# A change to a kernel

A Trainium2 kernel in raw Bass. Each change is traced through the code before it is run; then its result is given, and at the end why.

## The inputs

From the reference program:

~~~python
D_MODEL = 1024
BATCH = 1
SEQ = 512
DEPTH = 2
DEC_BATCH = 1
DEC_SEQ = 64
PAST_LEN = 512
F32 = jnp.float32
CHUNK = 64
N_EVEN = (DEPTH + 1) // 2
N_ODD = DEPTH // 2
EPS = 1e-6
A_HEADS = 4
A_DK = D_MODEL // A_HEADS
A_DV = D_MODEL // A_HEADS
A_QK = A_HEADS * A_DK
A_W = A_HEADS * A_DV
B_HEADS = 4
B_DK = D_MODEL // B_HEADS
B_DV = D_MODEL // B_HEADS
B_QK = B_HEADS * B_DK
B_W = B_HEADS * B_DV
ROPE_BASE = 10000.0
C_HEADS = 4
C_DK = D_MODEL // 2 // C_HEADS
C_DV = D_MODEL // C_HEADS
C_QK = C_HEADS * C_DK
C_W = C_HEADS * C_DV
C_RANK = 16
C_TAU = 16.0
D_DK = 128
D_DV = 128
D_HEADS = D_MODEL // D_DK
D_QK = D_HEADS * D_DK
D_W = D_HEADS * D_DV
CONV_W = 4
CONV_CH = 2 * D_QK + D_W
EVEN_IN = 2 * A_QK + 2 * A_W + 2 * B_QK + B_W + A_W + B_W + 2 * A_HEADS
ODD_IN = 2 * C_QK + C_W + C_RANK + 2 * D_QK + D_W + 2 * D_HEADS + C_W + D_W
kernel_name = 'hybrid_stream_mlstm_ret_gla_gdn'
~~~

The reference program's inputs, by name, type and shape:

~~~text
x_prompt: float32 [1, 512, 1024]
x_sample: float32 [1, 64, 1024]
c_prompt: float32 [1, 1024]
c_sample: float32 [1, 1024]
state_mlstm_C: float32 [1, 1, 4, 256, 256]
state_mlstm_n: float32 [1, 1, 4, 256]
state_mlstm_m: float32 [1, 1, 4]
state_ret: float32 [1, 1, 4, 256, 256]
state_gla: float32 [1, 1, 4, 128, 256]
state_gdn: float32 [1, 1, 8, 128, 128]
cache_gdn_conv: float32 [1, 1, 3, 3072]
w_ada: float32 [2, 1024, 3072]
b_ada: float32 [2, 3072]
g_pre: float32 [2, 1024]
g_post: float32 [2, 1024]
w_in_even: float32 [1, 1024, 9224]
b_if_even: float32 [1, 8]
g_head_even: float32 [1, 2048]
w_out_even: float32 [1, 2048, 1024]
w_in_odd: float32 [1, 1024, 7200]
w_a2: float32 [1, 16, 512]
b_a2: float32 [1, 512]
conv_w: float32 [1, 4, 3072]
a_log: float32 [1, 8]
dt_bias: float32 [1, 8]
g_head_odd: float32 [1, 2048]
w_out_odd: float32 [1, 2048, 1024]
~~~

## The kernel

This version passes the check below. Parts that the changes do not touch are left out, as marked.

~~~python
from contextlib import ExitStack
import numpy as np
import concourse.bass as bass
from concourse import mybir
F32 = mybir.dt.float32
F32R = mybir.dt.float32r
U32 = mybir.dt.uint32
ACT = mybir.ActivationFunctionType
ALU = mybir.AluOpType
AX = mybir.AxisListType
P = 128
D = 1024
# ... lines 13 to 17 left out
T = PT + 1
PAD = 2
EPS = 1e-6
NEG = -1e30
EVEN_H, GLA_H, GDN_H = 4, 4, 8
# ... lines 23 to 62 left out
        self.sem, self.per, self.first = sem, per, first
    def done(self, turn, k):
        return self.sem, turn * self.per + (self.first + k + 1)
# ... lines 66 to 138 left out
class Front:
    def __init__(self, nc, ph, M, IN, ada_at):
# ... lines 141 to 155 left out
        self.ss, self.ms, self.rs = sb("x_ss", [P, T]), sb("x_ms", [P, T]), sb("x_rs", [P, T])
# ... lines 157 to 191 left out
    def act(self, act, high_qk):
# ... lines 193 to 209 left out
        for t in range(T):
# ... lines 211 to 214 left out
            act.activation(self.junk[0:R, :], self.x[0:R, t, :], ACT.Square, accum_out=self.ss[0:R, t:t + 1]).then_inc(self.sq.sem, 1)
# ... lines 216 to 241 left out
    def pool(self, pool):
# ... lines 243 to 245 left out
        for t in range(T):
            R = rows(t)
            pool.wait_ge(*self.sq.done(0, t))
            pool.tensor_scalar(self.ms[0:R, t:t + 1], self.ss[0:R, t:t + 1], 1.0 / D, EPS, ALU.mult, ALU.add).then_inc(self.mean.sem, 1)
            pool.wait_ge(*self.mean.done(0, t))
            pool.tensor_tensor(self.rs[0:R, t:t + 1], self.ms[0:R, t:t + 1], M.c("half", R), ALU.pow).then_inc(self.rstd.sem, 1)
# ... lines 252 to 366 left out
class MemoryGates:
    def __init__(self, ph, M, IN, OUT, front):
# ... lines 369 to 375 left out
        self.loaded, self.taken, self.cleared = s("gate_rows_loaded", 16 * 3), s("gate_rows_taken", 4), s("gate_cleared", 2)
        self.S = {n: s("gate_ls_" + n) for n in ("abs", "exp", "plus", "log")}
# ... lines 378 to 409 left out
    def dve_abs(self, dve):
        dve.memset(self.mprev[:, 0:1], 0.0).then_inc(self.cleared.sem, 1)
        dve.memset(self.col[:], 0.0).then_inc(self.cleared.sem, 1)
# ... lines 413 to 433 left out
    def dve_rows(self, dve):
# ... lines 435 to 437 left out
        dve.wait_ge(*self.cleared.done(0, 0))
# ... lines 439 to 465 left out
    def dve_columns(self, dve):
        M, H, bank, col, bro, arg = self.M, EVEN_H, self.M["ps"][5], self.col, self.bro, self.arg
        dve.wait_ge(*self.cols_psum.done(0, 0))
        dve.wait_ge(*self.cleared.done(0, 1))
# ... lines 470 to 579 left out
class DeltaGates:
    def __init__(self, nc, ph, M, IN):
        sb, sig, H = ph.sb, ph.counter, GDN_H
# ... lines 583 to 589 left out
        (self.taken, self.abs_ready, self.exp_ready, self.exp_a, self.plus_ready, self.log_ready, self.rows_ready, self.cols_psum,
         self.args_ready, self.exps, self.beta, self.cleared) = (OneShot(nc, ph, "gate_" + n) for n in (
# ... lines 592 to 603 left out
    def dve_abs(self, dve):
        gi = self.gi[:]
        dve.wait_ge(self.taken.sem, 1)
        dve.memset(self.col[:], 0.0).then_inc(self.cleared.sem, 1)
# ... lines 608 to 649 left out
    def dve_columns(self, dve):
        M, H, bank, col, bro, arg = self.M, self.H, self.M["ps"][5], self.col, self.bro, self.arg
        dve.wait_ge(self.cols_psum.sem, 1)
        dve.wait_ge(self.cleared.sem, 1)
# ... lines 654 to 673 left out
        self.sem = nc.alloc_semaphore(f"{ph.name}_{name}")
        ph.counters.append(self)
def heads(nc, M, IN, OUT, kind):
# ... lines 677 to 695 left out
    with Phase(nc, M, {"A": "mlstm", "B": "retention", "C": "gla"}[kind], first=1) as ph:
        sb, sig = ph.sb, ph.counter
# ... lines 698 to 732 left out
        if kind == "A":
            E, arg = sb("E", [P, P]), sb("E_arg", [P, P])
            logit_ready, decay_ready = sig("logit_ready", T), sig("decay_ready", T)
# ... lines 736 to 739 left out
        if kind == "C":
# ... lines 741 to 746 left out
            wal = sig("w_a2_loaded", 16)
            Lg = {n: sig("ls_" + n) for n in ("abs", "exp", "plus", "log")}
            ls_psum, ls_copied = sig("ls_psum", 2), sig("ls_copied", 2)
            shifted, exps, eend_ready = sig("b_shifted"), sig("b_exps", 2), sig("block_exps")
            sc_ready, nS_ready = sig("state_scaled_ready", PT), led("state_new_ready", T)
        first = FirstLoads(ph, M, IN, {"A": "retention", "B": "output0", "C": "gdn"}[kind])
        NC = (NG + DV) // P
        after = {"A": (0, 2, 4, 5, 6, 7), "B": (0, 2, 4, 6), "C": (-1, -1, 0, 2)}[kind]
        wql = [sig(f"w_qk_loaded{i}", 16 * CT // 2) for i in range(2)]
        wvl = [sig(f"w_v_loaded{i}", 16 * len(range(i, NC, VS))) for i in range(VS)]
        qk_high, qk_low, v_high, v_low = sig("w_qk_split_high", CT), sig("w_qk_split_low", CT), sig("w_v_split_high", NC), led("w_v_split_low", NC)
        sl = sig("state_loaded", 32 if kind == "A" else 16)
        p_st, s_st = led("prompt_state_stored", 32 if kind == "A" else 16), led("sample_state_stored", 32 if kind == "A" else 16)
        qk_psum, qk_copied, qk_ready = sig("qk_psum", NP, lead=NP), led("qk_copied", NP), sig("qk_ready")
        filled, cleared = sig("filled"), sig("cleared", 2)
        gates_psum, tanh_done, scores_psum, scores_ready, nums_psum, squared, mean_ready, rstd_ready = (sig(n, T) for n in (
# ... lines 763 to 767 left out
        v_half, gates_half, gates_summed = sig("sample_v_half"), sig("sample_gates_half"), sig("sample_gates_summed")
        if kind == "A":
            den, hg_ready = sig("den_step", 4 * T), led("h_gated_ready", T)
        NL = {"A": 0, "B": 11, "C": 4}[kind]
        lk = sig("vector_step", NL)
# ... lines 773 to 806 left out
        with nc.Block() as block:
# ... lines 808 to 877 left out
            def _(pool):
# ... lines 879 to 881 left out
                with pool.Fori(0, H) as h:
                    for t in range(T):
# ... lines 884 to 886 left out
                        pool.tensor_scalar(sm[0:R, 4:5], sm[0:R, 3:4], ms_scale, EPS, ALU.mult, ALU.add).then_inc(mean_ready.sem, 1)
                        pool.wait_ge(*mean_ready.done(h, t))
                        pool.tensor_tensor(sm[0:R, 5:6], sm[0:R, 4:5], M.c("half", R), ALU.pow).then_inc(rstd_ready.sem, 1)
# ... lines 890 to 1156 left out
            def _(dve):
                dve.memset(v_sample[:], 0.0).then_inc(cleared.sem, 1)
                if kind != "A":
                    dve.memset(qk[:, :, TOK:], 0.0).then_inc(cleared.sem, 1)
                if kind == "A":
                    dve.memset(v[:, DV:NV], 1.0).then_inc(filled.sem, 1)
                    dve.wait_ge(*cleared.done(0, 0))
# ... lines 1164 to 1375 left out
                            if later and tt == PT - 1:
                                later.dve_take(dve, h)
                            for d in range(2):
                                last = dve.tensor_scalar(M["gT"][:, bass.ds(h * 2 + (g_row + d), 1), cols(tt)].rearrange("p a t -> p (a t)"),
                                                         PS[7][:, d * P:d * P + rows(tt)], M["vec"][:, bass.ds(h * 2 + (g_col + d), 1)],
                                                         None, ALU.mult)
                            last.then_inc(gT_copied.sem, 1)
                            if later and tt == PT - 1 and ahead is None:
                                later.dve_finish(dve, h)
                        if t in (1, 2):
                            low_qk(dve, ahead, t - 1)
                            if ahead is None and kind in "AC":
                                qk_slot_free(dve, H, t - 1)
                                first.dve_split(dve, qkl, qkh, t - 1)
                        if later and t == 0:
                            later_step(h)
                        if kind == "C" and gates and t < PT - 1:
                            (chain.dve_abs, chain.dve_plus, chain.dve_decay)[t](dve)
                        if kind == "C" and t < 2 and isinstance(h, int) and h == 1:
                            (chain.dve_rows, chain.dve_ends)[t](dve)
                    if kind != "C" or ahead is not None:
                        link.close()
                if kind == "A":
                    front.dve(dve, lambda ct: low_qk(dve, 0, ct))
                    dve.memset(qk[:, :, TOK:], 0.0).then_inc(cleared.sem, 1)
                elif kind == "B":
                    dve.sem_inc(qk_low.sem, 2)
                else:
                    for ct in range(2):
                        low_qk(dve, 0, ct)
                if lead:
                    turn(0, 1, True)
                if kind == "C":
                    turn(1, 2)
                    chain.dve_beta(dve)
                with dve.Fori(2 if kind == "C" else lead, H - 1) as h:
                    turn(h, h + 1)
                turn(H - 1, None)
def gdn_heads(nc, M, IN, OUT):
    H = GDN_H
    NL = len(LEVELS)
    W = 3 + SEQ + 3 + DEC
    C = W - 3
    S0 = SEQ + 3
    PS = M["ps"]
    w_in = IN["w_in_odd"][0].rearrange("(k p) n -> p k n", p=P)
    sec = [2 * D + RANK + i * D for i in range(3)] + [6 * D + RANK + 2 * H]
    TB = (4, 6, 2, 3, 5)
    LEVEL_FILL = ((38, 39, 40, 42, 43, 45), (45, 46, 47, 48, 49, 50), (50, 50, 51, 51, 52))
    END_FILL = ((52, 54, 55), (55, 57, 58), (58, 59, 60), (60, 61, 62), (62, 63, 64))
    def conv_cols(t):
        return slice(t * P, (t + 1) * P) if t < PT else slice(S0, S0 + DEC + PAD)
    with Phase(nc, M, "gdn", first=1) as ph:
        sb, sig = ph.sb, ph.counter
        place = M["x"][:].rearrange("p t d -> p (t d)")
        wraw = place[:, 0:4 * D].rearrange("p (a k c) -> p a k c", a=4, k=KT)
        wh, wl = M["w_high"], M["w_low"]
        pj, cvs, thc = sb("pre_conv", [P, 3, W]), sb("conv", [P, 3, C + PAD]), sb("tanh_conv", [P, 3, C])
        cv = cvs[:, :, 0:C]
        tk = sb("qkv_tokens", [P, T, 3, P])
        sqs = thc[:].rearrange("p a b -> p (a b)")[:, 0:T * 2 * P].rearrange("p (t a d) -> p t a d", t=T, a=2)
        kn, qn, kbe, kg, bv = (sb(n, [P, T, P]) for n in ("k_norm", "q_norm", "k_beta_decay", "k_end", "v_beta"))
        ss, ms, rn, mh = (sb(n, [P, T, 2]) for n in ("ss2", "ms2", "rn2", "minus_half"))
        sc = sb("scales", [P, 4, T])
        kT, qT = sb("kT", [P, TOK + PAD]), sb("qT", [P, TOK + PAD])
        E = sb("E", [P, 2, TOK])
        AT, atT = sb("AT", [P, TOK]), sb("attnT", [P, TOK + PAD])
        XX, Q = sb("X_and_XT", [P, 2, TOK + PAD]), sb("Q", [P, TOK + PAD])
        X, XT = XX[:, 0, :], XX[:, 1, :]
        wN = Q
        ML = sb("A_level", [P, 2, TOK + PAD])
        u, o_a, o_even, o_odd, g, sqj = (place[:, 4 * D + i * P:4 * D + (i + 1) * P] for i in range(6))
        o = (o_even, o_odd)
        zr, tz = (x[:].rearrange("p t d -> p (t d)")[:, 0:TOK] for x in (kn, qn))
        zs = sb("z_silu", [P, TOK])
        sm = sb("small", [P, 2, 4])
        St = [M["gates"][:, 0, i * P:(i + 1) * P] for i in range(2)]
        newc = M["gates"][:, 1, 0:144].rearrange("p (i c) -> p i c", i=2)
        cr = pj[0:72, 0, 0:2 * P].rearrange("p (i c) -> p i c", i=2)
        names = {"w_loaded0": 16, "w_loaded1": 16, "w_loaded2": 16, "w_loaded3": 16, "state_loaded": 16, "prompt_stored": 16,
# ... lines 1456 to 1462 stand in the diff
                 "YY_psum": 2 * NL, "XT_ready": 2 * NL, "X_psum": 2 * (NL - 1), "X_copied": 2 * (NL - 1), "sample_XT": 1, "w_psum": 1, "w_copied": 1, "kv_scaled": 1, "kg_scaled": 1, "bv_scaled": 1,
                 "u_psum": T, "u_copied": T, "o_psum": T, "o_copied": T, "o_ready": PT, "squared": T, "mean_ready": T, "rstd_ready": T,
                 "state_psum": T, "state_ready": T, "g_ready": T, "gT_psum": T, "gT_copied": T}
        names.update({"w_split_high": 4, "w_split_low": 4})
        led = {n: 1 for n in (
            "proj_copied", "cache_saved", "z_ready", "ss_ready", "tok_psum", "kq_psum", "attn_ready", "kv_scaled", "kg_scaled", "prompt_stored",
            "sample_stored", "state_ready", "u_copied", "o_psum", "o_copied", "o_ready", "g_ready", "gT_psum")}
        led.update(proj_psum=8, gT_copied=T)
        s = {n: sig(n, k, lead=led.get(n, 0)) for n, k in names.items()}
        first = FirstLoads(ph, M, IN, "output1")
        cleared = sig("cleared")
        cacheT_psum, cacheT_copied, cache_stored = sig("cache_psum", 2), sig("cache_copied", 2), sig("cache_stored", 32)
        def tiles(x, t):
            return x[0:rows(t), t * P:t * P + rows(t)]
        def stationary(x, t):
            n = array_rows(t)
            return x[0:n, t * P:t * P + n]
        def moving(x, t):
            return x[0:array_rows(t), t * P:t * P + rows(t)]
        def bank(n, t, width=DEC):
            return PS[n[0]][:, t * P:(t + 1) * P] if t < PT else PS[5][0:DEC + PAD, n[1]:n[1] + width]
        def blocks(x):
            return x.rearrange("p (t c) -> p t c", t=PT)
        def each_block(c):
            return c.rearrange("p (a c) -> p a c", a=1).broadcast_to([P, PT, P])
        N, Z, Y = Q, X, XT
        def group(i, sample=True):
            return ((0, 1), (2, 3) + ((PT,) if sample else ()))[i]
        def even_bank(t, n=DEC, width=DEC):
            return PS[2 + 4 * (t // 2)][:, t % 2 * P:(t % 2 + 1) * P] if t < PT else PS[6][0:n, 2 * P:2 * P + width]
        def odd_bank(t, n=DEC):
            return PS[3 + t // 2][:, t % 2 * P:(t % 2 + 1) * P] if t < PT else PS[5][0:n, 0:DEC]
        def half(i):
            return slice(2 * i * P, 2 * (i + 1) * P)
        def project(pe, h, a, b):
            for i in range(a, b) if h is not None else ():
                n, k = divmod(i, KT)
                ct, half = divmod(n, 2)
                if k == 0:
                    if half == 0:
                        pe.wait_ge(*s["w_split_low"].done(h, ct))
                    pe.wait_ge(*(s["proj_copied"].done(h, n - 2) if n >= 2 else s["proj_copied"].before(h, 0)))
                to = slice(half * HALF, (half + 1) * HALF)
                last = split_matmul(pe, PS[half][:, 0:HALF], (wh[:, ct % 2, k, :], wl[:, ct % 2, k, :]),
                                    (M["hT_high"][:, k, to], M["hT_low"][:, k, to]), k == 0, k == KT - 1)
                if k == KT - 1:
                    last.then_inc(s["proj_psum"].sem, 1)
        def slot_free(eng, h, ct):
            if ct >= 2:
                eng.wait_ge(*s["proj_psum"].done(h, 2 * (ct - 2) + 1))
            else:
                eng.wait_ge(*s["proj_psum"].done(h - 1, 2 * (ct + 2) + 1))
        def high(act, h, ct):
            if h is None:
                return
            act.wait_ge(*s[f"w_loaded{ct}"].done(h, 15))
            slot_free(act, h, ct)
            act.activation(wh[:, ct % 2], wraw[:, ct], ACT.Copy).then_inc(s["w_split_high"].sem, 1)
        def low(dve, h, ct):
            if h is None:
                return
            dve.wait_ge(*s["w_split_high"].done(h, ct))
            slot_free(dve, h, ct)
            dve.tensor_tensor(wl[:, ct % 2], wraw[:, ct], wh[:, ct % 2].bitcast(F32), ALU.subtract).then_inc(s["w_split_low"].sem, 1)
        def take_projection(act, h, n):
            if h is None:
                return
            ct, half = divmod(n, 2)
            if n == 0:
                act.wait_ge(*s["cache_saved"].before(h, 0))
            if n == 6:
                act.wait_ge(*s["z_ready"].before(h, 0))
                act.wait_ge(*s["kq_psum"].before(h, 0))
            act.wait_ge(*s["proj_psum"].done(h, n))
            if ct == 3:
                act.activation(zr[:, half * HALF:(half + 1) * HALF], PS[half][:, 0:HALF], ACT.Copy).then_inc(s["proj_copied"].sem, 1)
            elif half == 0:
                act.activation(pj[:, ct, 3:3 + HALF], PS[0][:, 0:HALF], ACT.Copy).then_inc(s["proj_copied"].sem, 1)
            else:
                act.activation(pj[:, ct, 3 + HALF:3 + SEQ], PS[1][:, 0:SEQ - HALF], ACT.Copy)
                act.activation(pj[:, ct, 6 + SEQ:W], PS[1][:, SEQ - HALF:HALF], ACT.Copy).then_inc(s["proj_copied"].sem, 1)
        def tanh_conv(act, h, ct):
            if h is None:
                return
            act.wait_ge(*s["conv_ready"].done(h, ct))
            if ct == 0:
                act.wait_ge(*s["ss_ready"].before(h, 0))
            act.activation(thc[:, ct, :], cv[:, ct, :], ACT.Tanh, scale=0.5).then_inc(s["tanh_conv"].sem, 1)
        def tanh_z(act, h):
            if h is None:
                return
            act.wait_ge(*s["proj_copied"].done(h, 7))
            act.activation(tz, zr, ACT.Tanh, scale=0.5).then_inc(s["tanh_z"].sem, 1)
        def convolve(dve, h, ct, j0=0, j1=4):
            if h is None:
                return
            if ct == 0 and j0 == 0:
                dve.wait_ge(*s["cache_saved"].before(h, 0))
                dve.wait_ge(*s["tok_psum"].before(h, 0))
# ... lines 1562 to 1595 left out
        def pe_turn(pe, h, ahead, previous):
# ... lines 1597 to 1599 left out
            def turn_tokens(t):
                for i in range(3):
                    last = pe.transpose(PS[TB[t]][0:array_rows(t), i * P:(i + 1) * P], cvs[:, i, conv_cols(t)], M.c("ident", P, P))
                last.then_inc(s["tok_psum"].sem, 1)
# ... lines 1604 to 1623 left out
            pe.wait_ge(*s["tok_copied"].done(h, T - 1))
# ... lines 1625 to 1686 left out
            pe.wait_ge(*s["kv_scaled"].done(h, 0))
            for t in range(T):
# ... lines 1689 to 1694 left out
                last = pe.matmul(out, kbe[0:array_rows(t), t, :], moving(XT, t), start=True, stop=True)
# ... lines 1696 to 1725 left out
        def act_turn(act, h, ahead, second):
            for t in range(T):
# ... lines 1728 to 1730 left out
                act.wait_ge(*s["tok_psum"].done(h, t))
                act.activation(tk[0:R, t, :, :], PS[TB[t]][0:R, 0:3 * P].rearrange("p (a d) -> p a d", a=3), ACT.Copy
                               ).then_inc(s["tok_copied"].sem, 1)
            act.wait_ge(*s["tok_copied"].done(h, T - 1))
            act.wait_ge(*s["silu_ready"].done(h, 2))
            act.activation(sqs, tk[:, :, 0:2, :], ACT.Square).then_inc(s["tok_squared"].sem, 1)
# ... lines 1737 to 1750 left out
            take_projection(act, ahead, 2)
            take_projection(act, ahead, 3)
            act.wait_ge(*s["X1_psum"].done(h, 0))
            act.activation(X[:, 0:SEQ], PS[4][:, :], ACT.Copy)
            act.activation(X[0:DEC, SEQ:TOK], PS[5][0:DEC, 0:DEC], ACT.Copy).then_inc(s["X1_copied"].sem, 1)
            for n in range(NL):
                for i in range(2):
                    act.wait_ge(*s["N_psum"].done(h, 2 * n + i))
                    last = act.activation(N[:, half(i)], PS[2 + 4 * i][:, 0:2 * P], ACT.Copy)
                    if i:
                        last = act.activation(N[0:DEC, SEQ:TOK], even_bank(PT), ACT.Copy)
                    last.then_inc(s["N_copied"].sem, 1)
                for i in range(2):
                    act.wait_ge(*s["Z_psum"].done(h, 2 * n + i))
                    last = act.activation(Z[:, half(i)], PS[3 + i][:, 0:2 * P], ACT.Copy)
                    if i and n < NL - 1:
                        last = act.activation(Z[0:DEC, SEQ:TOK], odd_bank(PT), ACT.Copy)
                    last.then_inc(s["Z_copied"].sem, 1)
                if n == 0:
                    high(act, ahead, 3)
                    take_projection(act, ahead, 4)
                    act.wait_ge(*s["scale_b"].done(h, 0))
                    for t in range(T):
                        R = rows(t)
                        last = act.activation(kg[0:R, t, :], tk[0:R, t, 1, :], ACT.Copy, scale=sc[0:R, 3, t:t + 1])
                    last.then_inc(s["kg_scaled"].sem, 1)
                elif n == 1:
                    tanh_conv(act, ahead, 0)
                    take_projection(act, ahead, 5)
                    for t in range(T):
                        R = rows(t)
                        last = act.activation(bv[0:R, t, :], tk[0:R, t, 2, :], ACT.Copy, scale=M["gcols"][0:R, 2, t, bass.ds(h, 1)])
                    last.then_inc(s["bv_scaled"].sem, 1)
                else:
                    tanh_conv(act, ahead, 1)
                    high(act, second, 0)
                for i in range(2) if n < NL - 1 else ():
                    act.wait_ge(*s["X_psum"].done(h, 2 * n + i))
                    last = act.activation(X[:, half(i)], PS[2 + 4 * i][:, 0:2 * P], ACT.Copy)
                    if i:
                        last = act.activation(X[0:DEC, SEQ:TOK], even_bank(PT), ACT.Copy)
                    last.then_inc(s["X_copied"].sem, 1)
            act.wait_ge(*s["w_psum"].done(h, 0))
            act.activation(wN[:, 0:SEQ], PS[2][:, :], ACT.Copy, scale=-1.0)
            act.activation(wN[:, SEQ:TOK], PS[5][:, 0:DEC], ACT.Copy, scale=-1.0).then_inc(s["w_copied"].sem, 1)
            for t in range(T):
                R = rows(t)
                act.wait_ge(*s["u_psum"].done(h, t))
                act.wait_ge(*s["o_psum"].before(h, t))
                act.activation(u[0:R, :], PS[6][0:R, 0:P], ACT.Copy).then_inc(s["u_copied"].sem, 1)
                act.wait_ge(*s["o_psum"].done(h, t))
                if t == 0:
                    act.wait_ge(*s["g_ready"].before(h, 0))
                elif t >= 2:
                    act.wait_ge(*s["o_ready"].done(h, t - 2))
                act.activation((o_a if t else o[0])[0:R, :], PS[7][0:R, P:2 * P], ACT.Copy).then_inc(s["o_copied"].sem, 1)
                act.wait_ge(*(s["o_ready"].done(h, t - 1) if t else s["o_copied"].done(h, t)))
                act.activation(sqj[0:R, :], o[t % 2][0:R, :], ACT.Square, accum_out=sm[0:R, t % 2, 0:1]).then_inc(s["squared"].sem, 1)
                if t == 0:
                    tanh_conv(act, ahead, 2)
                if t == 1:
                    take_projection(act, ahead, 6)
                if t == 4:
                    take_projection(act, ahead, 7)
                if t >= PT - 1:
                    i = t - PT + 1
                    act.wait_ge(*s["state_ready"].done(h, t))
                    act.dma_start(OUT[("pgdn", "sgdn")[i]][0, 0][bass.ds(h, 1)].rearrange("a p v -> p (a v)"), St[i][:]
                                  ).then_inc(s[("prompt_stored", "sample_stored")[i]].sem, 16)
        def dve_turn(dve, h, ahead, second):
            def norm(t):
                R = rows(t)
                dve.wait_ge(*s["rstd_ready"].done(h, t))
                dve.wait_ge(*s["gT_psum"].before(h, t))
                dve.tensor_scalar(g[0:R, :], o[t % 2][0:R, :], sm[0:R, t % 2, 2:3], None, ALU.mult).then_inc(s["g_ready"].sem, 1)
            def take_g(t):
                dve.wait_ge(*s["gT_psum"].done(h, t))
                dve.scalar_tensor_tensor(M["gT"][:, bass.ds(h + 8, 1), cols(t)].rearrange("p a t -> p (a t)"), gT_bank(t),
                                         M["vec"][:, bass.ds(h + 56, 1)], zs[:, cols(t)], ALU.mult, ALU.mult
                                         ).then_inc(s["gT_copied"].sem, 1)
# ... lines 1831 to 1844 stand in the diff
            def spread(x):
# ... lines 1846 to 1851 stand in the diff
                for t in range(T):
                    R = rows(t)
                    at = E[0:R, i, t * P:t * P + R]
# ... lines 1855 to 1860 stand in the diff
                    dve.wait_ge(*cacheT_psum.done(0, i))
                    dve.tensor_copy(cr[:, i, :], PS[i][0:72, 0:P]).then_inc(cacheT_copied.sem, 1)
            dve.wait_ge(*s["kk_psum"].done(h, 0))
            dve.wait_ge(*s["E_ready"].done(h, 1))
            dve.tensor_tensor(AT[:, 0:SEQ], PS[2][:, :], E[:, 1, 0:SEQ], ALU.mult)
            dve.tensor_tensor(AT[0:DEC, SEQ:TOK], PS[5][0:DEC, 0:DEC], E[0:DEC, 1, SEQ:TOK], ALU.mult).then_inc(s["A_ready"].sem, 1)
            dve.wait_ge(*s["A_ready"].done(h, 0))
            dve.tensor_tensor(blocks(Q[:, 0:SEQ]), blocks(AT[:, 0:SEQ]), each_block(M.c("levels")[:, 0:P]), ALU.mult)
            dve.tensor_tensor(tiles(Q, PT), tiles(AT, PT), M.c("levels", DEC)[:, 0:DEC], ALU.mult).then_inc(s["A1_ready"].sem, 1)
            dve.wait_ge(*s["A1_ready"].done(h, 0))
            dve.tensor_tensor(blocks(XT[:, 0:SEQ]), each_block(M.c("ident")), blocks(Q[:, 0:SEQ]), ALU.subtract)
# ... lines 1872 to 1881 stand in the diff
                    low(dve, ahead, 3)
                elif n == 2:
                    silu_conv(dve, ahead, 0)
                    dve.wait_ge(*s["Z_psum"].done(h, 2 * n + 1))
                    dve.tensor_tensor(XT[0:DEC, SEQ:TOK], XT[0:DEC, SEQ:TOK], odd_bank(PT), ALU.subtract).then_inc(s["sample_XT"].sem, 1)
                for i in range(2):
                    dve.wait_ge(*s["ZZ_psum"].done(h, 2 * n + i))
                    if n:
                        dve.wait_ge(*s["XT_ready"].done(h, 2 * (n - 1) + i))
                    last = dve.tensor_tensor(Y[:, half(i)], XT[:, half(i)], PS[2 + 4 * i][:, 0:2 * P], ALU.add)
                    if i and n < NL - 1:
                        last = dve.tensor_tensor(Y[0:DEC, SEQ:TOK], XT[0:DEC, SEQ:TOK], even_bank(PT), ALU.add)
                    last.then_inc(s["Y_ready"].sem, 1)
                for i in range(2):
                    dve.wait_ge(*s["YY_psum"].done(h, 2 * n + i))
                    dve.wait_ge(*s["Y_ready"].done(h, 2 * n + i))
                    last = dve.tensor_tensor(XT[:, half(i)], Y[:, half(i)], PS[3 + i][:, 0:2 * P], ALU.subtract)
                    if i and n < NL - 1:
                        last = dve.tensor_tensor(XT[0:DEC, SEQ:TOK], Y[0:DEC, SEQ:TOK], odd_bank(PT), ALU.subtract)
                    last.then_inc(s["XT_ready"].sem, 1)
            silu_conv(dve, ahead, 1)
            for t in range(T):
                R, S = rows(t), St[t // PT]
                if t == 0:
                    dve.wait_ge(*s["prompt_stored"].before(h, 0))
                if t == PT:
                    dve.wait_ge(*s["state_loaded"].done(h, 15))
                dve.wait_ge(*s["state_psum"].done(h, t))
                if t == 0:
                    dve.tensor_copy(S[:], PS[4][:, 0:P]).then_inc(s["state_ready"].sem, 1)
                else:
                    dve.wait_ge(*s["state_ready"].before(h, t))
                    dve.scalar_tensor_tensor(S[:], S[:], M["gcols"][:, 4, t, bass.ds(h, 1)], PS[4][:, 0:P], ALU.mult, ALU.add
                                             ).then_inc(s["state_ready"].sem, 1)
                dve.wait_ge(*s["o_copied"].done(h, t))
                if t:
                    if t >= 2:
                        dve.wait_ge(*s["g_ready"].done(h, t - 2))
                    dve.scalar_tensor_tensor(o[t % 2][0:R, :], PS[7][0:R, 0:P], M["gcols"][0:R, 0, t, bass.ds(h, 1)], o_a[0:R, :],
                                             ALU.mult, ALU.add).then_inc(s["o_ready"].sem, 1)
                    norm(t - 1)
                if t >= 2:
                    take_g(t - 2)
                if t == 0:
                    save_cache(dve, ahead)
                elif t == 1:
                    low(dve, second, 0)
                elif t == 2:
                    silu_conv(dve, ahead, 2)
            norm(T - 1)
# ... lines 1932 to 1942 stand in the diff
                    pool.wait_ge(*s["N_psum"].done(h, 2 * n - 3))
                lev = M.c("levels")[:, (n + 1) * P:(n + 2) * P]
                for t in range(T):
                    R = rows(t)
                    last = pool.tensor_tensor(tiles(ML[:, n % 2, :], t), tiles(AT, t), lev[0:R, 0:R], ALU.mult)
                last.then_inc(s["level_ready"].sem, 1)
            for t in range(T):
                R = rows(t)
                pool.wait_ge(*s["squared"].done(h, t))
                pool.sem_inc(M.passed, 1)
                pool.tensor_scalar(sm[0:R, t % 2, 1:2], sm[0:R, t % 2, 0:1], 1.0 / P, EPS, ALU.mult, ALU.add).then_inc(s["mean_ready"].sem, 1)
                pool.wait_ge(*s["mean_ready"].done(h, t))
                pool.tensor_tensor(sm[0:R, t % 2, 2:3], sm[0:R, t % 2, 1:2], M.c("half", R), ALU.pow).then_inc(s["rstd_ready"].sem, 1)
        with nc.Block() as block:
            @block.sync
            def _(sp):
                def load(h, ct):
                    sp.dma_start(wraw[:, ct], w_in[:, :, bass.ds(h * P + sec[ct], P)]).then_inc(s[f"w_loaded{ct}"].sem, 16)
                def load_G(h):
                    sp.wait_ge(*s["attn_ready"].before(h, 0))
                    sp.dma_start(E[:].rearrange("p i t -> p (i t)"), M["G_rows"][bass.ds(h, 1), :].broadcast_to([P, 2 * TOK])
                                 ).then_inc(s["G_loaded"].sem, 16)
                for ct in range(4):
                    sp.sem_inc(s[f"w_loaded{ct}"].sem, 16)
                with sp.Fori(1, H) as h:
                    for ct in range(4):
                        sp.wait_ge(*s["w_split_low"].done(h - 1, ct))
                        load(h, ct)
                    load_G(h - 1)
                sp.wait_ge(*s["w_split_low"].done(H - 1, 3))
                load_G(H - 1)
                first.start(sp)
                for i, name in enumerate(("pconv", "sconv")):
                    sp.wait_ge(*cacheT_copied.done(0, i))
                    sp.dma_start(OUT[name][0, 0].rearrange("r (c p) -> (r c) p", p=P), cr[:, i, :]).then_inc(cache_stored.sem, 16)
                sp.wait_ge(*s["prompt_stored"].before(H, 0))
                sp.wait_ge(*s["sample_stored"].before(H, 0))
                first.finish(sp)
                sp.wait_ge(*cache_stored.done(0, 31))
            @block.gpsimd
            def _(pool):
                ph.clear_left()
                pool.memset(mh[:], -0.5)
                with pool.Fori(0, H) as h:
                    pool_turn(pool, h)
            @block.tensor
            def _(pe):
                pe.wait_ge(M.first_psum, 4)
                pe.wait_ge(*s["proj_copied"].before(0, 0))
                pe.sem_inc(s["proj_psum"].sem, 2)
                project(pe, 0, 2 * KT, 8 * KT)
                pe_turn(pe, 0, 1, None)
                with pe.Fori(1, H - 1) as h:
                    pe_turn(pe, h, h + 1, h - 1)
                pe_turn(pe, H - 1, None, H - 2)
                turn_g(pe, H - 1, T - 2)
                turn_g(pe, H - 1, T - 1)
            @block.scalar
            def _(act):
                act.sem_inc(s["w_split_high"].sem, 2)
                for n in range(8):
                    take_projection(act, 0, n)
                    if n in (1, 3):
                        high(act, 0, n // 2 + 2)
                    if n == 5:
                        high(act, 1, 0)
                    if n in (3, 5, 7):
                        tanh_conv(act, 0, (n - 3) // 2)
                with act.Fori(0, H - 2) as h:
                    act_turn(act, h, h + 1, h + 2)
                act_turn(act, H - 2, H - 1, None)
                act_turn(act, H - 1, None, None)
            @block.vector
            def _(dve):
                dve.sem_inc(s["w_split_low"].sem, 2)
                dve.memset(pj[:, :, 0:3], 0.0).then_inc(cleared.sem, 1)
                for x in (cvs[:, :, C:C + PAD], kT[:, TOK:], qT[:, TOK:], XX[:, :, SEQ:], Q[:, SEQ:], ML[:, :, SEQ:], atT[:, SEQ:],
                          kg[:, PT, :], bv[:, PT, :]):
                    dve.memset(x, 0.0)
                for ct in range(3):
                    if ct < 2:
                        low(dve, 0, ct + 2)
                    convolve(dve, 0, ct)
                    if ct:
                        silu_conv(dve, 0, ct - 1)
                    else:
                        dve.memset(tk[:], 0.0)
                save_cache(dve, 0)
                silu_conv(dve, 0, 2)
                low(dve, 1, 0)
                with dve.Fori(0, H - 2) as h:
                    dve_turn(dve, h, h + 1, h + 2)
                dve_turn(dve, H - 2, H - 1, None)
                dve_turn(dve, H - 1, None, None)
def cacheT_of(M, h, ct):
    return M["cacheT"][:].rearrange("p (r c) -> p r c", r=3)[:, :, bass.ds(h + 8 * ct, 1)].rearrange("p r a -> p (r a)")
def new_cache_of(newc, i, h, ct):
    return newc[:, i, :].rearrange("p (r c) -> p r c", r=3)[:, :, bass.ds(h + 8 * ct, 1)].rearrange("p r a -> p (r a)")
def output(nc, M, IN, OUT, l):
    K, NQ = 16, D // QUARTER
    ORDER = (PT,) + tuple(range(PT))
    GROUPS = [(0, 2 * c, 2) for c in range(8)] + [(q, 4 * c, 4) for q in range(1, NQ) for c in range(4)]
    NORM = l == 0
    H = GDN_H
    RANKS, ALPHA, BETA = 0, 32, 64
    PS = M["ps"]
    def group(q, k):
        return k // 2 if q == 0 else 8 + 4 * (q - 1) + k // 4
    def g_group(pos, k):
        return 0 if pos == 0 else 1 + 2 * (pos - 1) + k // 8
    def step(q, pos):
        return T * q + pos
    with Phase(nc, M, f"output{l}") as ph:
        sb, sig = ph.sb, ph.counter
        gT, gh, gl, hT = M.gT[l], M.g_high[l], M.g_low[l], M.hT[1]
        pair = sb("sample_pair", [P, K, P], F32R)
        spare_at = nc.sbuf_base
        wt = sb("w_split", [P, 2, 2, K, QUARTER], F32R)
        raw = sb("w_raw", [P, 2, 4, QUARTER])
        first_w = M["x"][:].rearrange("p t d -> p (t d)")[:, 0:K * QUARTER].rearrange("p (k c) -> p k c", k=K)
        y = M["x"]
        spare = nc.alloc_sbuf_tensor_at(f"output{l}_spare", [P, 8 * D], F32, offset=spare_at)
        xs = spare[:, 0:3 * D].rearrange("p (a d) -> p a d", a=3)
        xn = spare[:, 3 * D:5 * D].rearrange("p (a d) -> p a d", a=2)
        ht = spare[:, 5 * D:7 * D].rearrange("p (a k t) -> p a k t", a=2, k=KT)
        gate = sb("gate", [P, 2, 2, QUARTER])
        sq, half = sb("squares", [P, QUARTER]), sb("sample_half", [DEC, QUARTER])
        ss = sb("ss", [P, T, NQ])
        tot, ms, rs, s2, m2, r2 = (sb(n, [P, T]) for n in ("ss_total", "ms", "rs", "x_ss", "x_ms", "x_rs"))
        w_loaded = [sig(f"w_loaded{i}", 16 * 6) for i in range(2)]
        gate_loaded = [sig(f"gate_loaded{i}", 64) for i in range(2)]
        w_hi, w_lo, g_hi, g_lo = sig("w_high", len(GROUPS)), sig("w_low", len(GROUPS)), sig("g_high", 9), sig("g_low", 9)
        y_psum, squared, gated = sig("y_psum", NQ * T), sig("y_squared", NQ * T), sig("y_gated", NQ * T)
        y_half, y_sum = sig("sample_half", NQ), sig("sample_sum", NQ)
        tot_ready, mean_ready, rstd_ready, x_ready = (sig(n, T) for n in ("ss_total_ready", "mean", "rstd", "x_ready"))
        x_loaded = [sig(f"x_loaded{i}", 32) for i in range(3)]
        x_stored = [sig(f"x_stored{i}", 32) for i in range(3)]
        if NORM:
            first = FirstLoads(ph, M, IN, "gla")
            xsq, mean2, rstd2, xn_ready, xT_psum, ev_act, ev_dve, h_hi, h_lo = (sig(n, T) for n in (
                "x_squared", "x_mean", "x_rstd", "xn", "xT_psum", "h_act", "h_dve", "h_high", "h_low"))
            pair_hi, pair_lo = sig("hT_pair_high"), sig("hT_pair_low")
# ... lines 2085 to 2088 left out
            wg_cleared, wg_loaded = sig("w_gates_cleared"), sig("w_gates_loaded", 16 * 4)
            wg_hi, wg_lo, signs, cache_loaded = sig("w_gates_high"), sig("w_gates_low"), sig("minus_dt"), sig("cache_loaded", 16)
            cache_psum, cache_copied = sig("cache_psum"), sig("cache_copied")
            gates_psum, gates_copied = sig("gates_psum", 2), sig("gates_copied", 6)
# ... lines 2093 to 2096 left out
        with nc.Block() as block:
# ... lines 2098 to 2156 left out
            def _(pool):
                ph.clear_left()
                def root(pos, total, mean, rstd, ready, mean_sig, rstd_sig):
# ... lines 2160 to 2162 left out
                    pool.tensor_scalar(mean[0:R, t:t + 1], total[0:R, t:t + 1], 1.0 / D, EPS, ALU.mult, ALU.add).then_inc(mean_sig.sem, 1)
                    pool.wait_ge(*mean_sig.done(0, pos))
                    pool.tensor_tensor(rstd[0:R, t:t + 1], mean[0:R, t:t + 1], M.c("half", R), ALU.pow).then_inc(rstd_sig.sem, 1)
                for pos in range(T):
                    root(pos, tot, ms, rs, tot_ready, mean_ready, rstd_ready)
# ... lines 2168 to 2228 left out
            def _(act):
# ... lines 2230 to 2243 left out
                def squares(q, pos):
# ... lines 2245 to 2256 left out
                    act.activation(sq[0:R, :], src, ACT.Square, accum_out=ss[0:R, t, q:q + 1]).then_inc(squared.sem, 1)
# ... lines 2258 to 2316 left out
            def _(dve):
# ... lines 2318 to 2344 left out
                def total(pos):
# ... lines 2346 to 2348 left out
                    dve.tensor_reduce(tot[0:R, t:t + 1], ss[0:R, t, :], AX.X, ALU.add).then_inc(tot_ready.sem, 1)
# ... lines 2350 to 2502 left out
~~~

## The check

Each version is built for the chip and then run in the instruction-level simulator with its race detector on. The run must end, and the outputs must be finite and agree with the reference within bounds. A version can fail by a data race, a semaphore race, a deadlock, NaN or inf, wrong values, a read of memory that it has not written, or a refusal by the build. The simulator fills memory that was never written with NaN and refuses most reads of bytes that still belong to an earlier tile.

## Change 1, to the kernel above

~~~diff
--- before.py
+++ after.py
@@ -1456,7 +1456,7 @@
                  "sample_stored": 16, "G_loaded": 16, "arg_ready": 1, "E_ready": 2, "proj_psum": 8, "proj_copied": 8,
                  "cache_put": 1, "conv_step": 9, "conv_ready": 3, "tanh_conv": 3, "silu_ready": 3, "cache_saved": 1, "tanh_z": 1,
                  "z_ready": 1,
-                 "tok_psum": T, "tok_copied": T, "tok_squared": 1, "ss_ready": 1, "ms_ready": 1, "rn_ready": 1, "scale_a": 1, "scale_b": 1,
+                 "tok_psum": T, "tok_copied": T, "tok_squared": 1, "ss_ready": 1, "ms_ready": 1, "rn_ready": 2, "scale_a": 2, "scale_b": 1,
                  "kq_norm": 1, "kq_psum": 1, "kq_copied": 1, "kk_psum": 1, "A_ready": 1, "attn_ready": 1, "level_ready": NL,
                  "A1_ready": 1, "XT1_ready": 1, "X1_psum": 1, "X1_copied": 1,
                  "N_psum": 2 * NL, "N_copied": 2 * NL, "Z_psum": 2 * NL, "Z_copied": 2 * NL, "ZZ_psum": 2 * NL, "Y_ready": 2 * NL,
@@ -1831,14 +1831,15 @@
             low(dve, ahead, 1)
             dve.wait_ge(*s["tok_squared"].done(h, 0))
             dve.tensor_reduce(ss[:], sqs, AX.X, ALU.add).then_inc(s["ss_ready"].sem, 1)
+            dve.wait_ge(*s["ss_ready"].done(h, 0))
+            dve.tensor_scalar(ms[:], ss[:], 0.25, EPS, ALU.mult, ALU.add).then_inc(s["ms_ready"].sem, 1)
             dve.wait_ge(*s["tanh_z"].done(h, 0))
             dve.wait_ge(*s["gT_copied"].before(h, 0))
             dve.scalar_tensor_tensor(zs[:], tz, 1.0, zr, ALU.add, ALU.mult).then_inc(s["z_ready"].sem, 1)
             dve.wait_ge(*s["rn_ready"].done(h, 0))
             dve.wait_ge(*s["kv_scaled"].before(h, 0))
             dve.wait_ge(*s["kg_scaled"].before(h, 0))
-            dve.tensor_scalar(sc[:, 0, :], rn[:, :, 1], 0.5, None, ALU.mult)
-            dve.tensor_scalar(sc[:, 1, :], rn[:, :, 0], 0.5 * P ** -0.5, None, ALU.mult).then_inc(s["scale_a"].sem, 1)
+            dve.tensor_scalar(sc[:, 0, :], rn[:, :, 1], 0.5, None, ALU.mult).then_inc(s["scale_a"].sem, 1)
             dve.wait_ge(*s["scale_a"].done(h, 0))
             def gcol(i):
                 return M["gcols"][:, i, :, bass.ds(h, 1)].rearrange("p t a -> p (t a)")
@@ -1846,6 +1847,9 @@
                 return x.rearrange("p (t a) -> p t a", a=1).broadcast_to([P, T, P])
             dve.wait_ge(*s["z_ready"].done(h, 0))
             dve.tensor_tensor(kn[:], tk[:, :, 1, :], spread(sc[:, 0, :]), ALU.mult)
+            dve.wait_ge(*s["rn_ready"].done(h, 1))
+            dve.tensor_scalar(sc[:, 1, :], rn[:, :, 0], 0.5 * P ** -0.5, None, ALU.mult).then_inc(s["scale_a"].sem, 1)
+            dve.wait_ge(*s["scale_a"].done(h, 1))
             dve.tensor_tensor(qn[:], tk[:, :, 0, :], spread(sc[:, 1, :]), ALU.mult).then_inc(s["kq_norm"].sem, 1)
             dve.wait_ge(*s["G_loaded"].done(h, 15))
             for i, name in ((1, "neg_strict"), (0, "neg_causal")):
@@ -1855,6 +1859,10 @@
                     last = dve.scalar_tensor_tensor(at, at, M["Gcol"][0:R, t, bass.ds(h, 1)],
                                                     M.c(name, R)[:, 0:R], ALU.subtract, ALU.add)
             last.then_inc(s["arg_ready"].sem, 1)
+            dve.tensor_tensor(sc[:, 2, :], sc[:, 0, :], gcol(1), ALU.mult)
+            dve.tensor_tensor(sc[:, 3, :], sc[:, 0, :], gcol(3), ALU.mult).then_inc(s["scale_b"].sem, 1)
+            dve.wait_ge(*s["scale_b"].done(h, 0))
+            dve.tensor_tensor(kbe[:], tk[:, :, 1, :], spread(sc[:, 2, :]), ALU.mult).then_inc(s["kv_scaled"].sem, 1)
             low(dve, ahead, 2)
             if ahead is None:
                 for i in range(2):
@@ -1872,10 +1880,6 @@
             dve.tensor_tensor(tiles(XT, PT), M.c("ident", DEC, DEC), tiles(Q, PT), ALU.subtract)
             dve.tensor_tensor(atT[0:DEC, SEQ:TOK], PS[5][0:DEC, DEC:2 * DEC], E[0:DEC, 0, SEQ:TOK], ALU.mult).then_inc(s["XT1_ready"].sem, 1)
             dve.tensor_tensor(atT[:, 0:SEQ], PS[3][:, :], E[:, 0, 0:SEQ], ALU.mult).then_inc(s["attn_ready"].sem, 1)
-            dve.tensor_tensor(sc[:, 2, :], sc[:, 0, :], gcol(1), ALU.mult)
-            dve.tensor_tensor(sc[:, 3, :], sc[:, 0, :], gcol(3), ALU.mult).then_inc(s["scale_b"].sem, 1)
-            dve.wait_ge(*s["scale_b"].done(h, 0))
-            dve.tensor_tensor(kbe[:], tk[:, :, 1, :], spread(sc[:, 2, :]), ALU.mult).then_inc(s["kv_scaled"].sem, 1)
             for n in range(NL):
                 convolve(dve, ahead, n)
                 if n == 1:
@@ -1932,11 +1936,10 @@
             take_g(T - 2)
             take_g(T - 1)
         def pool_turn(pool, h):
-            pool.wait_ge(*s["ss_ready"].done(h, 0))
+            pool.wait_ge(*s["ms_ready"].done(h, 0))
             pool.sem_inc(M.passed, 1)
-            pool.tensor_scalar(ms[:], ss[:], 0.25, EPS, ALU.mult, ALU.add).then_inc(s["ms_ready"].sem, 1)
-            pool.wait_ge(*s["ms_ready"].done(h, 0))
-            pool.tensor_tensor(rn[:], ms[:], mh[:], ALU.pow).then_inc(s["rn_ready"].sem, 1)
+            for i in (1, 0):
+                pool.tensor_tensor(rn[:, :, i], ms[:, :, i], mh[:, :, i], ALU.pow).then_inc(s["rn_ready"].sem, 1)
             pool.wait_ge(*s["A_ready"].done(h, 0))
             for n in range(NL):
                 if n >= 2:
~~~

### Trace

1. The diff, hunk by hunk.
 - Names table: `rn_ready` goes from 1 to 2 per turn, and `scale_a` from 1 to 2.
 - DVE turn, first hunk: `ms` is now computed on DVE behind a wait on `ss_ready`, incrementing `ms_ready`. The `sc[:, 0, :]` write gains the first `scale_a` increment, and the `sc[:, 1, :]` write leaves this place.
 - Second DVE hunk: a wait on `rn_ready.done(h, 1)`, the `sc[:, 1, :]` write and a wait on `scale_a.done(h, 1)` now stand between the `kn` and `qn` writes.
 - Third and fourth DVE hunks: `sc` rows 2 and 3, `scale_b`, `kbe` and `kv_scaled` move from after `attn_ready` to after `arg_ready`.
 - Pool turn: the Pool `tensor_scalar` on `ms` and its following wait go. The first wait becomes `ms_ready`. The pow is split into columns i = 1, then i = 0, with one `rn_ready` increment each.

2. Counts. The printed rule is `turn * self.per + (self.first + k + 1)`. With two per turn and no lead, `rn_ready.done(0, 0)` is 1 and `done(0, 1)` is 2. For h = 3 they are 7 and 8, and for h = 7 they are 15 and 16. Pool makes two increments per turn. `scale_a` has the same values, with two DVE increments. `ms_ready`, `scale_b` and `kv_scaled` keep one increment per turn. No increment is lost or doubled.

3. Does value 2h+1 of `rn_ready` mean the column that `sc[:, 0, :]` reads? The loop is `for i in (1, 0)`, so column 1 is written first, and DVE reads `rn[:, :, 1]` after `done(h, 0)`. It reads `rn[:, :, 0]` after `done(h, 1)`. Each Pool increment is attached to its own instruction, and the Trainium skill's GPSIMD page says an instruction completes when all eight cores are done and its writes have landed. The PSUM page calls this queue strict FIFO. The columns match.

4. `ss` and `ms` on DVE. `tensor_reduce(ss[:], ...)` increments `ss_ready`, and `dve.wait_ge(*s["ss_ready"].done(h, 0))` stands before the read. Pool reads `ms` after `ms_ready.done(h, 0)`. At turn h+1 DVE overwrites `ms`; both Pool reads of turn h were finished when DVE passed `rn_ready.done(h, 1)`. Both directions are ordered.

5. Can Pool overwrite `rn` at turn h+1 while DVE still reads turn h? Pool first waits for `ms_ready.done(h + 1, 0)`. DVE issues that `ms` write after it has passed `scale_a.done(h, 1)`, whose increment belongs to the last reader of `rn`. This closes.

6. `sc` rows. `kn` reads row 0 after `scale_a.done(h, 0)`, and `qn` reads row 1 after `scale_a.done(h, 1)`. Rows 2 and 3 are written later from row 0. The write of row 3 carries `scale_b`, and the wait on it covers the earlier row 2 write on the same FIFO queue. ACT read row 3 of the previous turn for `kg`; `dve.wait_ge(*s["kg_scaled"].before(h, 0))` stands above all these writes. The previous `kbe` read of row 2 is covered by `kv_scaled.before(h, 0)`. No fault here.

7. Is the earlier `kbe` write a hazard to PE's read in the previous turn? PE reads it in `pe.matmul(out, kbe[0:array_rows(t), t, :], moving(XT, t), ...)`, the matmuls that feed `w`. ACT then needs `w_psum` before `w_copied`. The PE lines from there to the state are left out, but DVE's own turn h-1 ends behind `o_copied.done(h - 1, T - 1)`. ACT issues that copy after its wait on `w_psum.done(h - 1, 0)`. The previous matmuls are therefore done before turn h of DVE. `kbe` has its own `sb` buffer, `tk` was already read for `kn`, and `gcols` is read with the same head index as before. This closes.

8. Could the moves make a cycle? DVE needs `rn_ready` 2h+2; Pool supplies it after `ms_ready` h+1, with nothing between the two pows. DVE issues that `ms` instruction before it asks for `rn_ready`. The moved `kbe` block waits only on its own `scale_b`. No cycle appears.

9. Operands. `rn[:, :, i]`, `ms[:, :, i]` and `mh[:, :, i]` are fp32 `[P, T]` views with partitions in dim 0 and a free step of 2 elements. All lie in SBUF. DVE `tensor_scalar` with two immediates is a form used elsewhere. There is no new buffer and no space growth.

10. The remaining operand of the pow is `mh`. Its only printed writer is in the Pool block: `pool.memset(mh[:], -0.5)`, with no `then_inc`. Which wait orders that memset before the first pow? In the old text Pool ran `tensor_scalar(ms[:], ...)` with an `ms_ready` increment after the memset, then waited for it. On a FIFO queue that completion also covered the memset. This is the same kind of cover as row 2 in step 6.

11. In the new text the Pool stream at h = 0 is:
 - `pool.memset(mh[:], -0.5)`, no increment
 - `pool.wait_ge(*s["ms_ready"].done(0, 0))`, value 1, now incremented by DVE
 - `pool.sem_inc(M.passed, 1)`
 - `pool.tensor_tensor(rn[:, :, 1], ms[:, :, 1], mh[:, :, 1], ALU.pow)`
 No Pool engine instruction that increments a semaphore lies between the memset and its reader. The pow reads exactly bytes that the memset writes.

12. Does some longer chain carry the memset's completion into `ms_ready`? DVE's `ms` waits for `ss_ready`, which comes behind `tok_squared` from ACT. ACT stands behind `tok_copied` and `silu_ready`, and those behind PE and DVE. The Pool counters printed in this phase are `rn_ready`, `level_ready`, `mean_ready` and `rstd_ready`, and all follow the first pow. So no printed edge leaves Pool after the memset. `M.passed` is a standalone `sem_inc`. The PSUM page of the Trainium skill says an increment on a sequencer instruction is no completion signal, and no printed wait uses it. Lines 1562 to 1595 and parts of the PE turn are left out, and so is the definition of `clear_left`, which in any case precedes the memset.

13. Does program order on Pool suffice? The GPSIMD page states that consecutive Pool instructions are not a barrier between cores. The stale read it describes needs a different core's partitions, whereas here each core would read its own 16, so the value on the chip is probably right. That does not supply the completion edge a race detector looks for. The code treats same-engine dependencies as needing one: Pool waits on `mean_ready` between `sm[..., 1:2]` and its pow, and DVE waits on `gate_cleared` many instructions after its memset. The new `mh` read has no such edge.

14. Later trips: at h = 1, Pool has waited on `mean_ready` from its own `tensor_scalar`, which follows the memset, so only the two pows of h = 0 are exposed. The first of them is met first. `mh[:, :, 0]` in the second pow is exposed in the same way.

15. Weighing. Counts, the column order, the moved `kbe` block and the buffer reuse all close. The single fault found is the lost completion edge from the `mh` memset to the first Pool pow, present on every schedule as a missing order. The values would likely be right, so the detector would be what reports it. The forecast is a data race on `minus_half` in the first turn; the doubt left is whether the detector accepts Pool queue order for this pair.

Verdict before the run: it fails with a data race (chance of passing: 27 in 100).

### Result

The version failed with a data race.

~~~text
RaceCondition: Single-core race (core 0)
READ(gdn_minus_half) without proper synchronization with prior op WRITE(gdn_minus_half) which is Pool instruction #159, but this READ is only synchronized with Pool instructions through #158.
Prior Instruction I-10997 :  PL Memset out=[dt.float32@gdn_minus_half_set:[[10, 128], [1, 10]]] mode=Const constant=3204448256 
Current Instruction I-11007 :  PL TensorTensor out=[dt.float32@gdn_rn2_set+1:[[10, 128], [2, 5]]] in=[dt.float32@gdn_ms2_set+1:[[10, 128], [2, 5]], dt.float32@gdn_minus_half_set+1:[[10, 128], [2, 5]]] op=AluOpType.pow  update:S[gdn_rn_ready]++1
~~~

## Trying a fix

Steps 10 to 12 found this fault: Pool #159 is the `mh` memset, I-11007 the column 1 pow, and the cover stops at #158. Filling `mh` on DVE ahead of the `ms` writes lets the existing `ms_ready` wait carry it, without another semaphore.

~~~diff
--- before.py
+++ after.py
@@ -1986,5 +1986,4 @@
             def _(pool):
                 ph.clear_left()
-                pool.memset(mh[:], -0.5)
                 with pool.Fori(0, H) as h:
                     pool_turn(pool, h)
@@ -2023,4 +2022,5 @@
                           kg[:, PT, :], bv[:, PT, :]):
                     dve.memset(x, 0.0)
+                dve.memset(mh[:], -0.5)
                 for ct in range(3):
                     if ct < 2:
~~~

The DVE memset precedes the first `ms` write on the same queue, and that write's `ms_ready` increment is what Pool awaits before both pows. No count or buffer changes. The remaining risk is a left-out line that relied on the old place of the Pool fill or of `kv_scaled`, or a second race hidden behind the first. The printed orders close, so a pass is likely. Chance of passing: 86 in 100.

The patched version passed the check.

The run confirms the cure: the race is gone and no second fault showed, though the patched version was not run on a chip. The edge is real: the DVE memset stands ahead of the `ms` write in DVE's queue, and Pool already waits on that write. No wait is added and change 1 is kept whole. Pool gives up its setup memset to DVE. The forecast's risk from left-out lines did not appear.

## Why change 1 failed

The rule comes from the message: Pool program order alone does not order a write before a later Pool read; a wait on the completion of the write or of a later Pool engine instruction, or an explicit drain, has to stand between. Before the change, Pool's wait on its own `tensor_scalar(ms[:], ...)` gave that cover.

On the chip, `mh`, `ms` and `rn` all start at partition 0, so each Q7 core reads only the 16 partitions of `mh` that it wrote itself. That is not the stale read of another core's partitions that the GPSIMD page describes, so the fault shown here is the checker's; no chip run was made.

The trace in hindsight. The forecast was right, by the right cause; steps 10 and 11 decided it. Step 9 went beyond the printed lines: every printed `tensor_scalar` with two immediates, apart from the new one, is on Pool, so "a form used elsewhere" is not shown for DVE; the patched version shows that the build and simulator accept it. The result settles step 15's doubt: the detector does not accept Pool queue order for this pair. The second exposed pow of step 14 has no message of its own; in the patched version the same `ms_ready` wait covers it.

To carry over. When a change takes an instruction whose completion is waited on off an engine's queue, list every earlier write in that queue that the wait also covered, such as a setup memset, and find what now orders that write before its readers, those on the same engine included.
